# A change to a kernel

A Trainium2 kernel in raw Bass. Each change is traced through the code before it is run; then its result is given, and at the end why.

## The inputs

From the reference program:

~~~python
D_MODEL = 1024
BATCH = 1
SEQ = 256
DEPTH = 2
BRANCH_WIDTH = 512
N_BRANCHES = 3
SWA_Q_HEADS = 8
SWA_KV_HEADS = 2
SWA_GROUP = SWA_Q_HEADS // SWA_KV_HEADS
SWA_HEAD_DIM = BRANCH_WIDTH // SWA_Q_HEADS
WINDOW = 128
N_BUCKETS = 32
MAX_DISTANCE = 128
CONV_CHANNELS = BRANCH_WIDTH
CONV_WIDTH = 31
MLA_HEADS = 8
MLA_Q_RANK = 256
MLA_KV_RANK = 128
MLA_NOPE_DIM = 64
MLA_ROPE_DIM = 32
MLA_V_DIM = BRANCH_WIDTH // MLA_HEADS
ROPE_THETA = 10000.0
Q_BLOCK = 128
D_FF = 4 * D_MODEL
EPS = 1e-6
NEG_INF = -1e30
IN_SPLIT_SIZES = (
    SWA_Q_HEADS * SWA_HEAD_DIM,
    SWA_KV_HEADS * SWA_HEAD_DIM,
    SWA_KV_HEADS * SWA_HEAD_DIM,
    2 * CONV_CHANNELS,
    MLA_Q_RANK,
    MLA_KV_RANK,
    MLA_ROPE_DIM,
    N_BRANCHES * D_MODEL,
)
IN_COLS = sum(IN_SPLIT_SIZES)
IN_SPLIT_POINTS = tuple(sum(IN_SPLIT_SIZES[: i + 1]) for i in range(len(IN_SPLIT_SIZES) - 1))
DEPTH_2 = 1
GRID_W = 64
CTX_LEN = 256
H_RET = 4
RET_DK = 128
RET_DV = 128
RET_W = H_RET * RET_DV
def setup_inputs(seed=0):
    out = dict(first_inputs(seed))
    for name, value in second_inputs(seed + 1).items():
        if name != "x":
            out[name + "_2"] = value
    return out
def setup_inputs(seed=0):
    import zlib
    import numpy as np
    out = dict(_drawn_inputs(seed))
    spreads = {}
    factors = {'swa_sinks': 5.902,
     'g_q_norm': 4.025,
     'g_kv_norm': 3.303,
     'b_conv_ln': 3.579,
     'norm_mix_post_2': 4.203,
     'norm_ffn_post_2': 6.246,
     'gdn_a_log_2': 2.812,
     'ret_gn_w_2': 4.008,
     'gdn_norm_w_2': 4.677}
    for name, (base, spread) in spreads.items():
        noise = np.random.default_rng([zlib.crc32(name.encode()), seed]).standard_normal(out[name].shape)
        drawn = base * np.exp(spread * noise) if base else spread * noise
        out[name] = jnp.asarray(drawn.astype(out[name].dtype))
    for name, factor in factors.items():
        out[name] = (out[name] * factor).astype(out[name].dtype)
    return out
~~~

## The kernel

This version passes the check below. Parts that the changes do not touch are left out, as marked.

~~~python
from contextlib import ExitStack
import numpy as np
import concourse.bass as bass
import concourse.mybir as mybir
ALU = mybir.AluOpType
ACT = mybir.ActivationFunctionType
AX = mybir.AxisListType
F32 = mybir.dt.float32
I32 = mybir.dt.int32
F32R = mybir.dt.float32r
P = 128
D = 1024
T = 256
KT = D // P
LAYERS = 2
# ... lines 16 to 19 left out
N_BUCKETS = 32
FF_TILES = 32
SEG = ((0, 128), (128, 384))
CHUNK = 4096
SLOTS = 4
MOD_CHUNKS = 12
LAYER_CHUNKS = 32
MIX_CHUNKS = 16
RH = 4
C = 128
EXPERTS = 64
ROUTED_SCALE = 2.5
TILE = 32
HEAVY, MIDDLE = 8, 26
# ... lines 34 to 36 left out
WHOLE_UNITS = HEAVY + (MIDDLE - HEAVY) // 2
MIXED_UNITS = LIGHT // 2
UNITS = WHOLE_UNITS + MIXED_UNITS
LIGHT_SLOT = WHOLE_UNITS * P
# ... lines 41 to 47 stand in the diff
        return [("main", u, 0, P)]
    if u < WHOLE_UNITS:
        r = HEAVY + 2 * (u - HEAVY)
        return [("main", r, 0, 64), ("main", r + 1, 64, 64)]
    j = u - WHOLE_UNITS
    light, spare = (LIGHT_SLOT + 64 * j) % P, (SPARE_SLOT + 64 * j) % P
# ... lines 54 to 57 left out
def unit_order():
    groups = {"1": list(range(HEAVY)), "2": list(range(HEAVY, WHOLE_UNITS)), "x": list(range(WHOLE_UNITS, UNITS))}
    return [groups[size].pop(0) for size in UNIT_SIZES]
ORDER_OF_UNITS = unit_order()
assert sorted(ORDER_OF_UNITS) == list(range(UNITS)) and UNITS % 2 == 0
def entries():
    out = [(-1, "main", EXPERTS)]
    for i, u in enumerate(ORDER_OF_UNITS):
        for kind, r, _, _ in unit_parts(u):
            out.append((i, kind, r))
    return out
ENTRIES = entries()
# ... lines 70 to 79 stand in the diff
for _name, _n in (("g_mix", 8), ("g_mlp", 8), ("g_q", 2), ("g_kv", 1), ("w_dw", 4 * CONV_W), ("b_dw", 4),
                  ("g_ln", 4), ("b_ln", 4), ("sinks", 8)):
# ... lines 82 to 92 left out
CP = {}
# ... lines 94 to 98 left out
    CP[_name] = _at
# ... lines 100 to 102 left out
ARENA = 28160
def tables():
# ... lines 105 to 112 left out
    half = N_BUCKETS // 2
# ... lines 114 to 125 left out
    for n in range(7):
        b = 1 << n
        pair = (i[:, None] // (2 * b)) == (i[None, :] // (2 * b))
# ... lines 129 to 133 left out
    put("row", np.tile(i[None, :].astype(np.float32), (P, 1)))
# ... lines 135 to 151 left out
def build(nc, stream, experts, params_once, params_layer, consts, positions, ctx_t, x_t, small, wt_rows, out):
    with ExitStack() as ctx:
        def sb(name, shape, dt=F32):
            return ctx.enter_context(nc.sbuf_tensor(name, shape, dt))
        def sem(name):
            return ctx.enter_context(nc.semaphore(name))
        ps = ctx.enter_context(nc.psum_tensor("ps", [P, 8, 512], F32))
        mem_at = -(-nc.sbuf_base // 32) * 32
        mem = sb("mem", [P, SLOTS * CHUNK + ARENA])
        arena = mem[:, SLOTS * CHUNK:]
        def placed(name, at_, dims, dt=F32R):
            return nc.alloc_sbuf_tensor_at(name, [P, *dims], dt, offset=mem_at + 4 * at_)
        xT = sb("xT", [P, KT, T])
        cst_at = -(-nc.sbuf_base // 32) * 32
# ... lines 166 to 211 left out
        bias_at = -(-nc.sbuf_base // 32) * 32
        bias = sb("bias", [P, HEADS, 384])
        rope_at = -(-nc.sbuf_base // 32) * 32
# ... lines 215 to 234 left out
        def T_(name, n=None, start=0):
            return cst[:, CP[name] + start:CP[name] + start + n]
# ... lines 237 to 239 left out
            return lay_all[:, l, LP[name] + k:LP[name] + k + 1]
        s_load = sem("inputs_loaded")
# ... lines 242 to 248 stand in the diff
        v_chain = sem("vector_step")
        a_chain = sem("scalar_step")
# ... lines 251 to 294 left out
        class Step:
            def __init__(self, eng, s):
                self.eng, self.s, self.n = eng, s, 0
            def __call__(self, ins):
                self.n += 1
                ins.then_inc(self.s, 1)
                self.eng.wait_ge(self.s, self.n)
            def restart(self):
                self.eng.sem_clear(self.s)
# ... lines 304 to 306 left out
        def pair(name):
            return ps[:, bank_of(name), :].rearrange("p (h t) -> p h t", h=2)
        def wait_free(eng, name, l):
            eng.wait_ge(free[bank_of(name)], at(l, BANK_PAIRS, PAIR_AT[name] // 2 + 1))
        def wait_read(eng, name, l):
            eng.wait_ge(free[bank_of(name)], at(l, BANK_PAIRS, PAIR_AT[name] // 2 + 2))
        def wait_full(eng, name, l):
# ... lines 314 to 316 left out
        NCHUNK = MOD_CHUNKS + LAYERS * LAYER_CHUNKS + MIX_CHUNKS
# ... lines 318 to 345 left out
        def store_bias(sp):
            sp.wait_ge(s_bc, 6)
            rows = bias_rows.rearrange("(q g) h k -> q (g h) k", g=QG)
            for j in range(QG):
                for i in range(6):
                    src = bias_tile(i)[N_BUCKETS * j:N_BUCKETS * (j + 1), :]
                    if i < 2:
                        q0 = 4 * (QG * i + j)
                        dst = rows[q0:q0 + 4, :, 0:128].rearrange("q g k -> g q k")
                        sp.dma_start(dst, src.rearrange("p (q k) -> p q k", q=4)).then_inc(s_bs, 16)
                    else:
                        q0 = 2 * (QG * (i - 2) + j)
                        dst = rows[q0:q0 + 2, :, 128:384].rearrange("q g k -> g q k")
                        sp.dma_start(dst, src.rearrange("p (q k) -> p q k", q=2)).then_inc(s_bs, 16)
        def load_bias(sp):
            sp.wait_ge(s_bs, 16 * 6 * QG)
            sp.dma_start(bias[:, :, :], bias_rows).then_inc(s_bl, 16)
# ... lines 363 to 410 left out
        merged2 = carve(14084, KT, T)
        mo = carve(16132, KT, T)
# ... lines 413 to 430 stand in the diff
        hid = carve(27696, 256)
        token_row = carve(2564, T)
        silu_g = carve(24328, 256)
        hidT = carve(24584, 2, 2, P)
        rw = carve(25096, 8, 2, 64)
        table = carve(26120, 2, UNITS)
        token_of = carve(26200, P)
        rank_expert = carve(26328, 64).bitcast(I32)
        spare_rows = rw[:, 7, :, :].rearrange("p a b -> p (a b)")[:, 0:3 * SPARE_BLOCKS].bitcast(I32).rearrange("p (c b) -> p c b", c=3)
        token_id = carve(26392, 2)
        scr = [work[0:EXPERTS, 64 * n:64 * n + 64] for n in range(2)]
        loads = work[:, 128:192]
        place = work[:, 192:320].rearrange("p (t e) -> p t e", t=2)
# ... lines 444 to 447 left out
        part = [work[0:EXPERTS, 620 + n:621 + n] for n in range(4)]
# ... lines 449 to 452 left out
        weight8_hi, weight8_lo = (rw[:, 6, n, 32:48] for n in range(2))
        slot = work[:, 672:688].rearrange("p (t j) -> p t j", t=2)
# ... lines 455 to 460 stand in the diff
        y_sum, y_scale = token_of[:, 0:4], token_of[:, 4:6]
        y_norm = mem[:, 3 * CHUNK:3 * CHUNK + 2048].rearrange("p (t n) -> p t n", t=2)
        def C2(name, n=C, start=0):
            o = CP[name] - CP_FIRST + start
# ... lines 465 to 519 left out
        assert len(F2_AT) == len(F2)
        full2 = [sem(f"result_full_{b}") for b in range(8)]
        free2 = [sem(f"result_free_{b}") for b in range(8)]
        events = {name: sem(name) for name in (
# ... lines 524 to 532 stand in the diff
            "ret_exps", "exponents",
            "last", "relative", "decays",
            "gq_exp", "gates_ready_2",
            "router_exp",
            "mod_rows", "mod_turned", "x_out", "vector_step_2",
# ... lines 538 to 558 stand in the diff
        unit_entries = [[n for n, e in enumerate(ENTRIES) if e[0] == i] for i in range(UNITS)]
        for i in range(UNITS):
            gate_up_at.append(gate_up_at[-1] + len(unit_entries[i]))
            down_at.append(down_at[-1] + 2 * len(unit_entries[i]))
        def gate_up_count(i):
# ... lines 564 to 581 stand in the diff
            return F2_AT[name] % 8
        def bank2(name, *dims):
# ... lines 584 to 588 left out
        def got(eng, name):
            eng.wait_ge(full2[b2(name)], F2_AT[name] // 8 + 1)
        def read(eng, name):
            eng.sem_inc(free2[b2(name)], 1)
# ... lines 593 to 598 left out
        def second_tensor(pe):
# ... lines 600 to 607 left out
            def take():
                c = chunk_at[0]
                chunk_at[0] += 1
                pe.wait_ge(landed[c % SLOTS], 16 * (c // SLOTS + 1))
# ... lines 612 to 683 left out
            def turned(name, src):
                room(pe, name)
                for h in range(4):
                    mm = nc.tensor.transpose(bank2(name)[:, h * P:(h + 1) * P], src(h), T_("ident", P))
# ... lines 688 to 881 left out
            def squares_part(first):
                def part(k):
# ... lines 884 to 890 left out
            stats("fnorm", squares_part(14), KT, T)
# ... lines 892 to 909 stand in the diff
            for t in range(2):
# ... lines 911 to 914 left out
            z.then_inc(E_("tables_full"), 1)
            for t in range(2):
                for n in range(2):
                    for j in range(4):
# ... lines 919 to 926 stand in the diff
                    z.then_inc(E_("gate_up_done"), 1)
            shared_in(0, 0, KT)
            pe.wait_ge(E_("routing"), 1)
            sel = [rw[:, 1, t, :] for t in range(2)]
# ... lines 931 to 936 left out
            mm(ps[:, 3, 192:256], C2("strict_f"), sel[1], start=False, stop=True).then_inc(E_("tables_full"), 1)
            shared_in(1, 0, 4)
            pe.wait_ge(E_("routing"), 2)
            mm(ps[0:64, 2, 0:2], C2("strict_f")[0:64, 0:64], spare_n[0:64, :], start=True, stop=True).then_inc(E_("tables_full"), 1)
            def shared_turn(t):
                pe.wait_ge(E_("expert_hidden_ready"), t + 1)
                for k in range(2):
                    z = nc.tensor.transpose(ps[:, t, k * P:(k + 1) * P], hid_shared[t][:, k * P:(k + 1) * P], T_("ident", P))
                z.then_inc(E_("hidden_turned"), 1)
            shared_in(1, 4, 6)
            pe.wait_ge(E_("routing"), 3)
            mm(ps[:, 2, 64:256], ones[0:64, :], own_parts, start=True, stop=True)
            mm(ps[:, 2, 256:320], expert_id[0:64, 0, :], by_rank, start=True, stop=True)
            mm(ps[:, 2, 320:320 + SPARE_BLOCKS], expert_id[0:64, 1, :], by_spare, start=True, stop=True).then_inc(E_("tables_full"), 1)
# ... lines 951 to 959 stand in the diff
                        z = mm(wide(ACC + 2 * t + n), hidT[:, t, k, :], weights_out(0, k, n), start=(k == 0), stop=(k == 1))
            z.then_inc(E_("down_done"), 1)
            pe.wait_ge(E_("routing"), 6)
# ... lines 963 to 1006 stand in the diff
                pe.wait_ge(E_("expert_hidden_ready"), i + 3)
                for k in range(2):
                    z = nc.tensor.transpose(ps[:, GU, k * P:(k + 1) * P], hid[:, k * P:(k + 1) * P], T_("ident", P))
                z.then_inc(E_("hidden_turned"), 1)
            def down(i):
                pe.wait_ge(E_("hidden_copied"), i + 3)
                if i:
                    pe.wait_ge(E_("y_by_vector"), 2 * i)
                for n in unit_entries[i]:
                    out_wait(pe, n)
                for half in range(2):
                    for k in range(2):
                        for j, n in enumerate(unit_entries[i]):
                            r = rows_of(i, j)
                            z = mm(wide(Y + half, r), hidT[:, 0, k, r.start:r.stop], weights_out(n, k, half), start=(k == 0), stop=(k == 1))
                            if k == 1:
                                z.then_inc(E_("down_done"), 1)
            def combine(i):
                pe.wait_ge(E_("gives_ready"), i + 1)
                for half in range(2):
                    pe.wait_ge(E_("y_by_vector"), 2 * i + half + 1)
                    for t in range(2):
                        for n, y in enumerate((y_hi, y_lo)):
# ... lines 1030 to 1052 stand in the diff
                    if k in (0, 4):
                        pe.wait_ge(E_(("y_by_scalar", "y_by_vector")[t]), 2 * UNITS + k // 4 + 1)
                    z = nc.tensor.transpose(ps[:, k // 2, (k % 2) * T + t * P:(k % 2) * T + (t + 1) * P], y_norm[:, t, k * P:(k + 1) * P], T_("ident", P))
                if k % 2 == 1:
                    z.then_inc(E_("turned"), 1)
# ... lines 1058 to 1061 left out
        def second_scalar(act):
            link = Step(act, E_("scalar_step_2"))
            A = nc.scalar.activation
            for i in range(4):
                act.wait_ge(s_end, 4 * (LAYERS - 1) + i + 1)
                A(sq_x[:, 2 * i:2 * i + 2, :], xT[:, 2 * i:2 * i + 2, :], ACT.Square).then_inc(E_("squares"), 1)
# ... lines 1068 to 1070 left out
            def copy_mod(i):
# ... lines 1072 to 1074 left out
                nc.scalar.copy(mod_row(i), bank2(f"m{i}")).then_inc(E_("mod_rows"), 1)
# ... lines 1076 to 1080 left out
            for i in range(4):
                act.wait_ge(E_("x_steps"), i + 1)
                A(sq2[:, 2 * i:2 * i + 2, 0:T], xT[:, 2 * i:2 * i + 2, :], ACT.Square).then_inc(E_("squares"), 1)
# ... lines 1084 to 1113 left out
            def conv_input(name, dst, dims):
                got(act, name)
                nc.scalar.copy(dst, bank2(name, dims)).then_inc(E_("conv_inputs"), 1)
# ... lines 1117 to 1268 left out
            for i in range(4):
                got(act, f"wo{i}")
                A(sq_post[:, 2 * i:2 * i + 2, :], bank2(f"wo{i}", 2), ACT.Square, scale=0.5).then_inc(E_("squares"), 1)
            act.wait_ge(E_("mean_squares"), 12)
            A(stat3[:, 0:T], stat3[:, 0:T], ACT.Sqrt).then_inc(E_("roots"), 1)
            for i in range(4):
                act.wait_ge(E_("x_steps"), i + 5)
                A(sq_post[:, 2 * i:2 * i + 2, :], xT[:, 2 * i:2 * i + 2, :], ACT.Square).then_inc(E_("squares"), 1)
# ... lines 1277 to 1284 left out
        def experts_scalar(act, link):
            A = nc.scalar.activation
            act.wait_ge(E_("tables_full"), 1)
# ... lines 1288 to 1294 stand in the diff
                    act.wait_ge(E_("expert_hidden_ready"), t)
                A(silu_g, ps[:, t, 0:256], ACT.Silu).then_inc(E_("silu_done"), 1)
            def copy_hidden(dst, bank, n):
                act.wait_ge(E_("hidden_turned"), n)
# ... lines 1299 to 1319 stand in the diff
                        act.wait_ge(E_("combined"), i)
                    nc.scalar.copy(y_hi[:, 512 * half:512 * half + 512], ps[:, 2 + half, :]).then_inc(E_("y_by_scalar"), 1)
            A(token_of[:, 6:7], ones[:, 0:1], ACT.Sqrt)
# ... lines 1323 to 1329 stand in the diff
            A(y_scale, y_scale, ACT.Sqrt).then_inc(E_("roots"), 1)
            act.wait_ge(E_("roots"), 14)
            for half in range(2):
                A(y_norm[:, 0, 512 * half:512 * half + 512], ps[:, 4 + half, :], ACT.Identity, scale=y_scale[:, 0:1]).then_inc(E_("y_by_scalar"), 1)
        l2 = [a.rearrange("p h d -> p (h d)") for a in [gkt[:, h, :, :] for h in range(4)] + [gvt[:, h, :, :] for h in range(2)]]
        rowb = [carve(27432 + 128 * n, C) for n in range(2)]
        distm = [carve(27688 + 128 * n, C) for n in range(2)]
# ... lines 1337 to 1357 stand in the diff
            sp.wait_ge(s_out, 32)
        def spare_loads(pool):
            rows = experts.rearrange("e p (c n) -> (e p c) n", c=3)
            last = (EXPERTS + 1) * P * 3 - 1
# ... lines 1362 to 1380 stand in the diff
            cp, red = nc.vector.tensor_copy, nc.vector.tensor_reduce
            def inv(a, src, n):
# ... lines 1383 to 1708 left out
            for n, nm in enumerate(("wr", "wg")):
                for i in range(4):
# ... lines 1711 to 1713 left out
                    got(dve, name)
                    link(stt(m if n == 0 else g, g, 1.0, bank2(name, 2), ALU.add, ALU.mult))
# ... lines 1716 to 1721 stand in the diff
                for k in range(2):
# ... lines 1723 to 1752 left out
            for t in range(2):
# ... lines 1754 to 1766 left out
                ssum = rw[:, 5, t, 32:33]
                link(red(ssum, wt[:, t, :], AX.X, ALU.add))
# ... lines 1769 to 1778 stand in the diff
            ts(token_row[:, 0:P], row, 1.0, None, ALU.add)
            ts(token_row[:, P:T], row, 129.0, None, ALU.add)
            cp(expert_id[E, 0, :], C2("col", 1)[E].broadcast_to([EXPERTS, P]))
            link(ts(expert_id[E, 1, :], C2("col", 1)[E].broadcast_to([EXPERTS, P]), -1000.0, None, ALU.add))
            dve.wait_ge(E_("tables_full"), 2)
# ... lines 1784 to 1804 left out
            dve.sem_inc(E_("routing"), 1)
# ... lines 1806 to 1808 left out
            def hidden(dst, src, bank, weight, n):
                dve.wait_ge(E_("silu_done"), n)
                if weight is None:
                    tt(dst, src, ps[:, bank, 256:512], ALU.mult).then_inc(E_("expert_hidden_ready"), 1)
# ... lines 1813 to 1819 stand in the diff
            ts(scr[0][:, 0:SPARE_BLOCKS], row[E, 0:SPARE_BLOCKS], spare_at, None, ALU.is_ge)
            ts(by_spare, row[E, 0:SPARE_BLOCKS], part[1], None, ALU.is_lt)
            link(ts(part[2], spare_at, float(BLOCK), float(SPARE_SLOT), ALU.mult, ALU.add))
            link(tt(by_spare, by_spare, scr[0][:, 0:SPARE_BLOCKS], ALU.mult))
# ... lines 1824 to 1831 stand in the diff
            link(ts(spare_f[:, 0, :], ps[:, 2, 320:320 + SPARE_BLOCKS], 1000.0, float(3 * P), ALU.add, ALU.mult))
            ts(p3, C2("col", 1), 3.0, None, ALU.mult)
            link(cp(all_parts, ps[:, 2, 64:256].rearrange("p (v e) -> p v e", v=3)))
            for c in (2, 1, 0):
                z = ts(spare_f[:, c, :], spare_f[:, 0, :], p3, float(c), ALU.add, ALU.add)
            link(z)
# ... lines 1838 to 1844 stand in the diff
            link(tt(rw[:, 3, :, :], rw[:, 3, :, :], both(2), ALU.mult))
            link(stt(place, place, 1.0, rw[:, 3, :, :], ALU.add, ALU.add))
            link(tt(place, place, bi, ALU.mult))
# ... lines 1848 to 1873 left out
            dve.sem_inc(E_("routing"), 1)
            dve.wait_ge(E_("tables_full"), 5)
# ... lines 1876 to 1878 left out
            for first in (LIGHT_SLOT, SPARE_SLOT):
                for j in range(2):
                    at_ = first + 64 * j
                    r = slice(at_ % P, at_ % P + 64)
                    n = len(range(WHOLE_UNITS + j, UNITS, 2))
# ... lines 1884 to 1901 stand in the diff
                ts(give[i % 2][:, :], token_row, table[:, 0, q:q + 1], None, ALU.is_equal).then_inc(E_("gives_ready"), 1)
                for half in range(2):
                    dve.wait_ge(E_("y_by_scalar"), 2 * i + half + 1)
                    o = slice(512 * half, 512 * half + 512)
                    tt(y_lo[:, o], ps[:, 2 + half, :], y_hi[:, o].bitcast(F32), ALU.subtract).then_inc(E_("y_by_vector"), 1)
# ... lines 1907 to 1912 left out
            for half in range(2):
                ts(y_norm[:, 1, 512 * half:512 * half + 512], ps[:, 6 + half, :], y_scale[:, 1:2], None, ALU.mult).then_inc(E_("y_by_vector"), 1)
            for k in range(KT):
                dve.wait_ge(E_("turned"), 4 + k // 2 + 1)
# ... lines 1917 to 1921 left out
        def _(sp):
            sp.dma_start(lay_all[:, :, :], params_layer).then_inc(s_lay, 16)
            for n in range(2):
                sp.dma_start(xT[:, 4 * n:4 * n + 4, :], x_t[:, 4 * n:4 * n + 4, :]).then_inc((s_x, s_x2)[n], 16)
            sp.dma_start(slot_raw[0][:, 0:2048], stream[ORDER[0], :, 0:2048]).then_inc(s_first, 16)
            sp.dma_start(slot_raw[0][:, 2048:], stream[ORDER[0], :, 2048:]).then_inc(landed[0], 16)
            sp.dma_start(pos_i[:, :], positions).then_inc(s_load, 16)
            sp.dma_start(cst[:, :], consts[:, 0:CP_FIRST]).then_inc(s_load, 16)
            sp.dma_start(vec[:, :], params_once).then_inc(s_load, 16)
            for i, chunk in enumerate(ORDER):
                if i == 0:
                    continue
                sp.wait_ge(used[i % SLOTS], i // SLOTS + 1)
                sp.dma_start(slot_raw[i % SLOTS][:, :], stream[chunk]).then_inc(landed[i % SLOTS], 16)
# ... lines 1936 to 1940 left out
        def _(pool):
            spare_loads(pool)
        @block.tensor
        def _(pe):
# ... lines 1945 to 2059 left out
                        mm = nc.tensor.transpose(ps[:, T_BANK + n % 2, s * P:(s + 1) * P], probs[:, n % 3, s * P:(s + 1) * P], T_("ident", P))
# ... lines 2061 to 2200 left out
        def _(act):
# ... lines 2202 to 2342 left out
        def _(dve):
            link = Step(dve, v_chain)
            tt, ts, stt = nc.vector.tensor_tensor, nc.vector.tensor_scalar, nc.vector.scalar_tensor_tensor
# ... lines 2346 to 2406 left out
            for l in range(LAYERS):
# ... lines 2408 to 2454 left out
                def wide(a, n):
                    return a.rearrange("p (o t) -> p o t", o=1).broadcast_to([32, n, T])
# ... lines 2457 to 2641 left out
    S = 2064
# ... lines 2643 to 2653 left out
def arrays_of(i):
# ... lines 2655 to 2664 left out
    down = np.concatenate([a["w_down_2"][0], a["w_sh_down_2"]])
# ... lines 2666 to 2668 left out
    experts = np.concatenate([gu, dn], 2)
# ... lines 2670 to 2707 left out
~~~

## The check

Each version is built for the chip and then run in the instruction-level simulator with its race detector on. The run must end, and the outputs must be finite and agree with the reference within bounds. A version can fail by a data race, a semaphore race, a deadlock, NaN or inf, wrong values, a read of memory that it has not written, or a refusal by the build. The simulator fills memory that was never written with NaN and refuses most reads of bytes that still belong to an earlier tile. The race detector takes semaphore waits and drains, with what follows from them, as order. Queue order serves between TensorE's matmuls and transposes, except in the row-tile case below; on another engine it does not order a compute instruction's write after an earlier compute instruction's read, whatever the distance. It also counts as data races, when nothing orders them, two engines on one PSUM bank and 32-partition quadrant, reads included; two matmuls from different row tiles of one tiling mode into one bank and quadrant; and two Pool instructions in which different Q7 cores both read or both write the same 16 partitions, the cores being counted from each operand's start partition. A wait on an engine's compute instruction covers its earlier compute instructions. Most reads of SBUF or PSUM bytes last written under another tensor's name are refused, padding included.

## Change 1, to the kernel above

~~~diff
--- before.py
+++ after.py
@@ -41,7 +41,9 @@
 SPARE_SLOT = LIGHT_SLOT + LIGHT * TILE
 assert SPARE_BLOCKS == 2 * MIXED_UNITS and LIGHT % 2 == 0 and SPARE_SLOT % 64 == 0
 PIECE = 2048
-MAIN_RING = 10
+MAIN_RING = 11
+PLACE_PAIRS = ((0, 1), (2, 3), (4, 5), (7, 8), (9, 10))
+LATE_PLACE = 6
 SPARE_RING = 2
 def unit_parts(u):
     if u < HEAVY:
@@ -70,10 +72,31 @@
 def pieces():
     out = []
     for i in range(-1, UNITS):
-        for c in range(3):
-            out += [(n, c) for n, e in enumerate(ENTRIES) if e[0] == i and e[1] == "main"]
+        for kind in ("gate_up", "down"):
+            out += [(n, kind) for n, e in enumerate(ENTRIES) if e[0] == i and e[1] == "main"]
     return out
 PIECES = pieces()
+assert PIECES[:2] == [(0, "gate_up"), (0, "down")]
+def piece_places():
+    users = [[] for _ in range(MAIN_RING)]
+    out = {}
+    def last_use(a):
+        if not users[a]:
+            return -1
+        n, kind = users[a][-1]
+        return 2 * ENTRIES[n][0] + 2 + (kind == "down")
+    def other(a):
+        return next((sum(pair) - a for pair in PLACE_PAIRS if a in pair), None)
+    for n, kind in PIECES:
+        if kind == "gate_up":
+            places = min(PLACE_PAIRS, key=lambda p: (max(last_use(a) for a in p), p))
+        else:
+            places = (min(range(MAIN_RING), key=lambda a: (last_use(a), -(last_use(other(a)) if other(a) is not None else 999), a)),)
+        out[n, kind] = (places, [users[a][-1] for a in places if users[a]], sum(out[u][0][0] == places[0] for u in out))
+        for a in places:
+            users[a].append((n, kind))
+    return out
+PLACE_OF = piece_places()
 SPARES = [n for n, e in enumerate(ENTRIES) if e[1] == "spare"]
 LP = {}
 _at = 0
@@ -242,7 +265,7 @@
         s_lay = sem("layer_params_loaded")
         s_first = sem("first_half_chunk_landed")
         s_x2 = sem("x_second_half_loaded")
-        landed = [sem(f"chunk_landed_{s}") for s in range(SLOTS)]
+        landed = [sem(f"chunk_or_rows_landed_{s}") for s in range(SLOTS)]
         used = [sem(f"chunk_used_{s}") for s in range(SLOTS)]
         full = [sem(f"bank_full_{b}") for b in range(2)]
         free = [sem(f"bank_free_{b}") for b in range(2)]
@@ -413,18 +436,19 @@
         oh = carve(18180, 2, RH, C)
         stat3 = carve(8964, 2 * T)
         h2T = carve(2820, KT, T)
-        main_at = [PIECE * n for n in range(6)] + [SLOTS * CHUNK + 4872 + PIECE * n for n in range(4)]
+        main_at = [PIECE * n for n in range(6)] + [3 * CHUNK + PIECE] + [SLOTS * CHUNK + 4872 + PIECE * n for n in range(4)]
         main_place = [placed(f"expert_main_{n}", a, [PIECE], F32) for n, a in enumerate(main_at)]
+        main_pair = {p: placed(f"expert_main_{p[0]}_{p[1]}", main_at[p[0]], [CHUNK], F32) for p in PLACE_PAIRS}
         spare_in = [placed(f"spare_in_{n}", SLOTS * CHUNK + 13064 + CHUNK * n, [CHUNK], F32) for n in range(2)]
         spare_out = [placed(f"spare_out_{n}", SLOTS * CHUNK + a, [PIECE], F32) for n, a in enumerate((21256, 384))]
-        xg = [mem[:, 3 * CHUNK + 2048 * n:3 * CHUNK + 2048 * (n + 1)].rearrange("p (k s) -> p k s", k=KT) for n in range(2)]
+        xg = [mem[:, 3 * CHUNK + 1024 * n:3 * CHUNK + 1024 * (n + 1)].rearrange("p (k s) -> p k s", k=KT) for n in range(2)]
         own_slot = placed("own_slot", 3 * CHUNK, [16, P])
         in_unit = placed("in_unit", 3 * CHUNK + 2048, [16, 3, UNITS])
         match = mem[:, 3 * CHUNK + 2048:3 * CHUNK + 3072].rearrange("p (t j e) -> p t j e", t=2, j=8)
         work = mem[:, 3 * CHUNK + 3400:3 * CHUNK + 4096]
-        h2_hi = [nc.alloc_sbuf_tensor_at(f"h2_rounded_{t}", [P, D], F32R, offset=bias_at + 4096 * t) for t in range(2)]
-        h2_lo = [nc.alloc_sbuf_tensor_at("h2_rest_0", [P, D], F32R, offset=bias_at + 8192), placed("h2_rest_1", SLOTS * CHUNK + 23304, [D])]
-        pick = [nc.alloc_sbuf_tensor_at(f"pick_{n}", [P, 2, 256], F32R, offset=at_) for n, at_ in enumerate((rope_at, cst_at + 4 * CP["causal"]))]
+        h2_rows = nc.dram_tensor("h2_rows", (T, D), F32, kind="Internal").ap()
+        rows_in = [nc.alloc_sbuf_tensor_at(f"rows_in_{n}", [P, D], F32, offset=bias_at + 4096 * n) for n in range(3)]
+        rows_in.append(placed("rows_in_3", SLOTS * CHUNK + 23304, [D], F32))
         give = [nc.alloc_sbuf_tensor_at(f"give_{n}", [P, T], F32R, offset=at_) for n, at_ in enumerate((csil_w_at, cst_at + 4 * CP["causal"] + 2048))]
         y_hi = placed("y_rounded", SLOTS * CHUNK + 2824, [D])
         y_lo = placed("y_rest", SLOTS * CHUNK + 3848, [D])
@@ -455,6 +479,8 @@
         slot_table = rw[:, 3, :, :].rearrange("p a b -> p (a b)")[:, 0:2 * UNITS].rearrange("p (v q) -> p v q", v=2)
         slot_i, unit_i = (rw[:, 6, n, 0:16].bitcast(I32) for n in range(2))
         expert_id = rw[:, 5:7, :, :].rearrange("p v a b -> p v (a b)")
+        row_f = rw[:, 4, 0, 0:UNITS]
+        row_id = rw[:, 5, 0, 0:UNITS].bitcast(I32)
         spare_f = rw[:, 4, :, :].rearrange("p a b -> p (a b)")[:, 0:3 * SPARE_BLOCKS].rearrange("p (c b) -> p c b", c=3)
         all_parts = match.rearrange("p t j e -> p (t j e)")[:, 512:704].rearrange("p (v e) -> p v e", v=3)
         hid_shared = [hid, carve(27440, 256)]
@@ -524,9 +550,9 @@
             "squares", "pairs_summed", "modulated", "unit_squares", "heads_ready",
             "decay_ready", "ret_keys_scaled", "ret_scores", "ret_scores_decayed",
             "spread", "level_mask", "inverse", "u_copied", "rhs", "w_copied", "spread_q", "vnew", "queries", "tail", "heads_normed", "branch_inputs", "merged2",
-            "tables_full", "turned", "gathered", "gate_up_half", "gate_up_done", "hidden_turned", "down_done",
-            "combined", "h2_rounded", "silu_done", "gathered_copied", "hidden_copied", "y_by_scalar",
-            "h2_rest", "routing", "expert_hidden_ready", "picks_ready", "gives_ready", "y_by_vector",
+            "tables_full", "turned", "gathered", "gate_up_done", "hidden_turned", "down_done",
+            "combined", "rows_copied", "rows_stored", "silu_done", "gathered_copied", "hidden_copied", "y_by_scalar",
+            "routing", "expert_hidden_ready", "gives_ready", "y_by_vector",
             "scalar_step_2", "loads2",
             "mean_squares", "roots", "x_steps", "normed", "copied", "pads_clear", "conv_inputs",
             "convs", "decay_exps",
@@ -538,21 +564,24 @@
         )}
         main_landed = [sem(f"expert_landed_{n}") for n in range(MAIN_RING)]
         spare_in_landed = [sem(f"spare_in_landed_{n}") for n in range(SPARE_RING)]
+        rows_landed, chunks_counted = landed, 16 * (NCHUNK // SLOTS)
         spare_out_landed = [sem(f"spare_out_landed_{n}") for n in range(SPARE_RING)]
         gate_up_at, down_at = [1, 2], [1]
-        def main_at_ring(n, c):
-            return PIECES.index((n, c)) % MAIN_RING
-        def main_wait(pe, n, c):
-            pe.wait_ge(main_landed[main_at_ring(n, c)], 16 * (PIECES.index((n, c)) // MAIN_RING + 1))
-        def in_wait(pe, n, c):
+        def main_buffer(n, kind):
+            places = PLACE_OF[n, kind][0]
+            return main_pair[places] if kind == "gate_up" else main_place[places[0]]
+        def main_wait(pe, n, kind):
+            places, _, earlier = PLACE_OF[n, kind]
+            pe.wait_ge(main_landed[places[0]], 16 * (earlier + 1))
+        def in_wait(pe, n):
             if ENTRIES[n][1] == "main":
-                main_wait(pe, n, c)
-            elif c == 0:
+                main_wait(pe, n, "gate_up")
+            else:
                 m = SPARES.index(n)
                 pe.wait_ge(spare_in_landed[m % SPARE_RING], 32 * (m // SPARE_RING + 1))
         def out_wait(pe, n):
             if ENTRIES[n][1] == "main":
-                main_wait(pe, n, 2)
+                main_wait(pe, n, "down")
             else:
                 m = SPARES.index(n)
                 pe.wait_ge(spare_out_landed[m % SPARE_RING], 16 * (m // SPARE_RING + 1))
@@ -564,18 +593,13 @@
             return gate_up_at[i + 2]
         def down_count(i, n):
             return down_at[i + 1] - (1 - n) * len(unit_entries[i])
-        def main_free(eng, n, c):
-            at_ = PIECES.index((n, c))
-            if at_ < MAIN_RING:
-                return
-            m, used_by = PIECES[at_ - MAIN_RING]
-            i = ENTRIES[m][0]
-            if used_by == 2:
-                eng.wait_ge(E_("down_done"), down_count(i, 1) if m else 1)
-            elif used_by == 1 or m == 0:
-                eng.wait_ge(E_("gate_up_done"), gate_up_count(i) if m else 2)
-            else:
-                eng.wait_ge(E_("gate_up_half"), gate_up_count(i) - 2)
+        def main_free(eng, n, kind):
+            for m, used_by in PLACE_OF[n, kind][1]:
+                i = ENTRIES[m][0]
+                if used_by == "down":
+                    eng.wait_ge(E_("down_done"), down_count(i, 1) if m else 1)
+                else:
+                    eng.wait_ge(E_("gate_up_done"), gate_up_count(i) if m else 2)
         def E_(name):
             return events[name]
         def b2(name):
@@ -892,18 +916,17 @@
             for b in range(8):
                 pe.wait_ge(free2[b], (len(F2) - b + 7) // 8)
             experts_tensor(pe)
-        def gather_bank(g, i):
-            return 1 if g else (1, 0, 2, 3)[i]
+        def rows_bank(i, half):
+            return 1 if i else (1, 0)[half]
         def experts_tensor(pe):
             mm = nc.tensor.matmul
             ones_m = ones[:, :]
             GU, XG, Y, ACC = 0, 1, 2, 4
             def weights_in(n, k):
-                if ENTRIES[n][1] == "spare":
-                    return spare_in[SPARES.index(n) % SPARE_RING][:, :].rearrange("p (m k c) -> p k m c", m=4, k=KT)[:, k]
-                return main_place[main_at_ring(n, k // 4)][:, :].rearrange("p (m k c) -> p k m c", m=4, k=4)[:, k % 4]
+                whole = main_buffer(n, "gate_up") if ENTRIES[n][1] == "main" else spare_in[SPARES.index(n) % SPARE_RING]
+                return whole[:, :].rearrange("p (m k c) -> p k m c", m=4, k=KT)[:, k]
             def weights_out(n, k, half):
-                place = main_place[main_at_ring(n, 2)] if ENTRIES[n][1] == "main" else spare_out[SPARES.index(n) % SPARE_RING]
+                place = main_buffer(n, "down") if ENTRIES[n][1] == "main" else spare_out[SPARES.index(n) % SPARE_RING]
                 return place[:, :].rearrange("p (m k c) -> p k m c", m=8, k=2)[:, k, 4 * half:4 * half + 4]
             def wide(b, rows=slice(0, P)):
                 return ps[rows, b, :].rearrange("p (m c) -> p m c", m=4)
@@ -919,8 +942,7 @@
                         z = nc.tensor.transpose(ps[:, ACC + 2 * t + n, j * P:(j + 1) * P], h2T[:, 4 * n + j, t * P:(t + 1) * P], T_("ident", P))
                     z.then_inc(E_("turned"), 1)
             def shared_in(t, first, last):
-                for c in range(2):
-                    main_wait(pe, 0, c)
+                main_wait(pe, 0, "gate_up")
                 for k in range(first, last):
                     z = mm(wide(t), h2T[:, k, t * P:(t + 1) * P], weights_in(0, k), start=(k == 0), stop=(k == KT - 1))
                 if last == KT:
@@ -951,9 +973,9 @@
             shared_in(1, 6, KT)
             shared_turn(0)
             shared_turn(1)
-            main_wait(pe, 0, 2)
+            main_wait(pe, 0, "down")
             pe.wait_ge(E_("hidden_copied"), 2)
-            pe.wait_ge(E_("h2_rest"), 4)
+            pe.wait_ge(E_("rows_copied"), 4)
             for t in range(2):
                 for n in range(2):
                     for k in range(2):
@@ -963,44 +985,27 @@
             for j in range(16):
                 z = mm(ps[:, 3, 0:3 * UNITS], own_slot[:, j, :], in_unit[:, j, :, :].rearrange("p v q -> p (v q)"), start=(j == 0), stop=(j == 15))
             z.then_inc(E_("tables_full"), 1)
-            pe.wait_ge(E_("routing"), 7)
-            nc.tensor.transpose(ps[0:UNITS, 2, 0:P], table[:, 0, :], T_("ident", P)).then_inc(E_("tables_full"), 1)
-            pe.wait_ge(E_("routing"), 8)
-            groups = UNITS // 2
-            def token_rows(g):
-                pe.wait_ge(E_("gathered_copied"), 4 * g)
-                for j in range(2):
-                    q = ORDER_OF_UNITS[2 * g + j]
-                    z = mm(ps[:, XG, j * P:(j + 1) * P], T_("ident", P)[0:UNITS, q:q + 1].broadcast_to([UNITS, P]), token_of[0:UNITS, :], start=True, stop=True)
-                z.then_inc(E_("tables_full"), 1)
-            def gather(g, i):
-                if i == 0:
-                    pe.wait_ge(E_("picks_ready"), g + 1)
-                elif g:
-                    pe.wait_ge(E_("gathered_copied"), 4 * g + i)
-                for j in range(2):
-                    k = 2 * i + j
-                    for n, h2 in enumerate((h2_hi, h2_lo)):
-                        for t in range(2):
-                            z = mm(ps[:, gather_bank(g, i), 256 * j:256 * j + 256], h2[t][:, k * P:(k + 1) * P], pick[g % 2][:, t, :],
-                                   start=(n == 0 and t == 0), stop=(n == 1 and t == 1))
+            def turn_rows(i, half):
+                if half == 0:
+                    pe.wait_ge(rows_landed[i % 4], chunks_counted + 16 * (i // 4 + 1))
+                if i:
+                    pe.wait_ge(E_("gathered_copied"), 2 * i + half)
+                for j in range(4):
+                    k = 4 * half + j
+                    z = nc.tensor.transpose(ps[:, rows_bank(i, half), j * P:(j + 1) * P], rows_in[i % 4][:, k * P:(k + 1) * P], T_("ident", P))
                 z.then_inc(E_("gathered"), 1)
             def rows_of(i, j):
                 _, _, first, width = unit_parts(ORDER_OF_UNITS[i])[j]
                 return slice(first, first + width)
             def gate_up(i):
-                g, o = i // 2, (i % 2) * P
-                pe.wait_ge(E_("gathered_copied"), 4 * g + 4)
+                pe.wait_ge(E_("gathered_copied"), 2 * i + 2)
                 pe.wait_ge(E_("hidden_copied"), 2 + i)
+                for n in unit_entries[i]:
+                    in_wait(pe, n)
                 for k in range(KT):
-                    if k % 4 == 0:
-                        for n in unit_entries[i]:
-                            in_wait(pe, n, k // 4)
                     for j, n in enumerate(unit_entries[i]):
                         r = rows_of(i, j)
-                        z = mm(wide(GU, r), xg[g % 2][:, k, o + r.start:o + r.stop], weights_in(n, k), start=(k == 0), stop=(k == KT - 1))
-                        if k == 3:
-                            z.then_inc(E_("gate_up_half"), 1)
+                        z = mm(wide(GU, r), xg[i % 2][:, k, r.start:r.stop], weights_in(n, k), start=(k == 0), stop=(k == KT - 1))
                         if k == KT - 1:
                             z.then_inc(E_("gate_up_done"), 1)
             def turn(i):
@@ -1030,23 +1035,18 @@
                             z = mm(ps[:, ACC + 2 * t + half, :], give[i % 2][:, t * P:(t + 1) * P], y[:, 512 * half:512 * half + 512],
                                    start=False, stop=True, skip_group_check=True)
                 z.then_inc(E_("combined"), 1)
-            token_rows(0)
-            for i in range(4):
-                gather(0, i)
-            token_rows(1)
+            for half in range(2):
+                turn_rows(0, half)
             for i in range(UNITS):
-                g = i // 2 + 1
                 gate_up(i)
-                if g < groups:
-                    gather(g, 2 * (i % 2))
+                if i + 1 < UNITS:
+                    turn_rows(i + 1, 0)
                 if i:
                     combine(i - 1)
                 turn(i)
-                if g < groups:
-                    gather(g, 2 * (i % 2) + 1)
+                if i + 1 < UNITS:
+                    turn_rows(i + 1, 1)
                 down(i)
-                if i % 2 == 1 and g + 1 < groups:
-                    token_rows(g + 1)
             combine(UNITS - 1)
             for k in range(KT):
                 for t in range(2):
@@ -1288,7 +1288,7 @@
             A(rw[:, 0, :, :], ps[:, 2, 0:P].rearrange("p (t e) -> p t e", t=2), ACT.Exp, scale=-1.0).then_inc(E_("router_exp"), 1)
             for i in range(4):
                 act.wait_ge(E_("turned"), i + 1)
-                nc.scalar.copy(h2_hi[i // 2][:, 512 * (i % 2):512 * (i % 2) + 512], ps[:, 4 + i, :]).then_inc(E_("h2_rounded"), 1)
+                nc.scalar.copy(rows_in[2 + i // 2][:, 512 * (i % 2):512 * (i % 2) + 512], ps[:, 4 + i, :]).then_inc(E_("rows_copied"), 1)
             for t in range(2):
                 act.wait_ge(E_("gate_up_done"), t + 1)
                 if t:
@@ -1299,21 +1299,20 @@
                 nc.scalar.copy(dst, ps[:, bank, 0:256].rearrange("p (k s) -> p k s", k=2)).then_inc(E_("hidden_copied"), 1)
             for t in range(2):
                 copy_hidden(hidT[:, t, :, :], t, t + 1)
-            def copy_gathered(g, i):
-                act.wait_ge(E_("gathered"), 4 * g + i + 1)
-                nc.scalar.copy(xg[g % 2][:, 2 * i:2 * i + 2, :], ps[:, gather_bank(g, i), :].rearrange("p (k s) -> p k s", k=2)).then_inc(E_("gathered_copied"), 1)
-            for i in range(4):
-                copy_gathered(0, i)
+            def copy_gathered(i, half):
+                act.wait_ge(E_("gathered"), 2 * i + half + 1)
+                nc.scalar.copy(xg[i % 2][:, 4 * half:4 * half + 4, :], ps[:, rows_bank(i, half), :].rearrange("p (k s) -> p k s", k=4)).then_inc(E_("gathered_copied"), 1)
+            for half in range(2):
+                copy_gathered(0, half)
             for i in range(UNITS):
-                g = i // 2 + 1
                 act.wait_ge(E_("gate_up_done"), gate_up_count(i))
                 act.wait_ge(E_("expert_hidden_ready"), i + 2)
                 A(silu_g, ps[:, 0, 0:256], ACT.Silu).then_inc(E_("silu_done"), 1)
-                if g < UNITS // 2:
-                    copy_gathered(g, 2 * (i % 2))
+                if i + 1 < UNITS:
+                    copy_gathered(i + 1, 0)
                 copy_hidden(hidT[:, 0, :, :], 0, i + 3)
-                if g < UNITS // 2:
-                    copy_gathered(g, 2 * (i % 2) + 1)
+                if i + 1 < UNITS:
+                    copy_gathered(i + 1, 1)
                 for half in range(2):
                     act.wait_ge(E_("down_done"), down_count(i, half))
                     if i:
@@ -1323,7 +1322,7 @@
             act.wait_ge(E_("combined"), UNITS)
             for t in range(2):
                 for half in range(2):
-                    z = A(xg[1].rearrange("p k s -> p (k s)")[:, 1024 * t + 512 * half:1024 * t + 512 * half + 512], ps[:, 4 + 2 * t + half, :], ACT.Square,
+                    z = A(mem[:, 3 * CHUNK + 2048 + 1024 * t + 512 * half:3 * CHUNK + 2560 + 1024 * t + 512 * half], ps[:, 4 + 2 * t + half, :], ACT.Square,
                           accum_out=y_sum[:, 2 * t + half:2 * t + half + 1])
             z.then_inc(E_("squares"), 1)
             act.wait_ge(E_("mean_squares"), 14)
@@ -1337,21 +1336,22 @@
         def sync_tail(sp):
             for s in range(SLOTS):
                 sp.wait_ge(used[s], NCHUNK // SLOTS + 1)
-            def load(row, n, c):
-                at_ = main_at_ring(n, c)
-                place = main_place[at_][:, :]
-                if c == 2:
-                    return sp.dma_start(place, row[:, CHUNK:]).then_inc(main_landed[at_], 16)
-                half = row[:, 0:CHUNK].rearrange("p (m h n) -> p h m n", m=4, h=2)[:, c]
-                return sp.dma_start(place.rearrange("p (m n) -> p m n", m=4), half).then_inc(main_landed[at_], 16)
-            for c in range(3):
-                load(experts[EXPERTS], 0, c)
+            def load(row, n, kind):
+                part = row[:, 0:CHUNK] if kind == "gate_up" else row[:, CHUNK:]
+                sp.dma_start(main_buffer(n, kind)[:, :], part).then_inc(main_landed[PLACE_OF[n, kind][0][0]], 16)
+            for _, kind in PIECES[:2]:
+                load(experts[EXPERTS], 0, kind)
+            for t in range(2):
+                sp.wait_ge(E_("rows_copied"), 2 * t + 2)
+                sp.dma_start(h2_rows[t * P:(t + 1) * P, :], rows_in[2 + t][:, :]).then_inc(E_("rows_stored"), 16)
             sp.wait_ge(E_("routing"), 4)
-            for n, c in PIECES[3:]:
+            for n, kind in PIECES[2:]:
                 r = ENTRIES[n][2]
                 e = sp.value_load(rank_expert[0:1, r:r + 1], min_val=0, max_val=EXPERTS - 1)
-                main_free(sp, n, c)
-                load(experts[bass.ds(e, 1), :, :].rearrange("a p n -> (a p) n"), n, c)
+                main_free(sp, n, kind)
+                if PLACE_OF[n, kind] == ((LATE_PLACE,), [], 0):
+                    sp.wait_ge(E_("routing"), 7)
+                load(experts[bass.ds(e, 1), :, :].rearrange("a p n -> (a p) n"), n, kind)
             for half in range(2):
                 sp.wait_ge(E_("x_out"), half + 1)
                 sp.dma_start(out[:, 4 * half:4 * half + 4, :], xT[:, 4 * half:4 * half + 4, :]).then_inc(s_out, 16)
@@ -1362,19 +1362,38 @@
             def load(dst, c, r, s):
                 pool.indirect_dma_start(dst, None, rows, bass.IndirectOffsetOnAxis(ap=spare_rows[:, c, r:r + 1], axis=0),
                                         bounds_check=last, oob_is_err=False).then_inc(s, 16)
-            pool.wait_ge(E_("routing"), 5)
-            for m in range(0, len(SPARES), 2):
-                i = ENTRIES[SPARES[m]][0]
-                if m:
-                    before = ENTRIES[SPARES[m - 1]][0]
-                    pool.wait_ge(E_("gate_up_done"), gate_up_count(before))
+            def spare_ins(m):
                 for j in range(2):
                     for c in range(2):
                         load(spare_in[j][:, PIECE * c:PIECE * (c + 1)], c, ENTRIES[SPARES[m + j]][2], spare_in_landed[j])
-                if m:
-                    pool.wait_ge(E_("down_done"), down_count(before, 1))
+            def spare_outs(m):
                 for j in range(2):
                     load(spare_out[j][:, :], 2, ENTRIES[SPARES[m + j]][2], spare_out_landed[j])
+            def fetch_rows(i):
+                q = ORDER_OF_UNITS[i]
+                if i >= 4:
+                    pool.wait_ge(E_("gathered"), 2 * (i - 4) + 2)
+                pool.indirect_dma_start(rows_in[i % 4][:, :], None, h2_rows, bass.IndirectOffsetOnAxis(ap=row_id[:, q:q + 1], axis=0),
+                                        bounds_check=T - 1, oob_is_err=False).then_inc(rows_landed[i % 4], 16)
+            pool.wait_ge(E_("routing"), 5)
+            spare_ins(0)
+            spare_outs(0)
+            pool.wait_ge(E_("rows_stored"), 32)
+            pool.wait_ge(E_("routing"), 8)
+            for i in range(5):
+                fetch_rows(i)
+            m = 0
+            for i in range(UNITS):
+                spares = len(unit_entries[i]) == 4
+                m += 2 * spares
+                if spares and m < len(SPARES):
+                    pool.wait_ge(E_("gate_up_done"), gate_up_count(i))
+                    spare_ins(m)
+                if i + 5 < UNITS:
+                    fetch_rows(i + 5)
+                if spares and m < len(SPARES):
+                    pool.wait_ge(E_("down_done"), down_count(i, 1))
+                    spare_outs(m)
         def second_vector(dve):
             link = Step(dve, E_("vector_step_2"))
             tt, ts, stt = nc.vector.tensor_tensor, nc.vector.tensor_scalar, nc.vector.scalar_tensor_tensor
@@ -1716,6 +1735,9 @@
                     read(dve, name)
                     if n:
                         tt(m, m, g, ALU.add).then_inc(E_("merged2"), 1)
+            for n in range(2):
+                z = nc.vector.memset(rows_in[n][:, :], 0.0)
+            link(z)
             for i in range(4):
                 got(dve, f"wo{i}")
                 dve.wait_ge(E_("squares"), i + 10)
@@ -1769,10 +1791,6 @@
                 link(nc.vector.reciprocal(ssum, ssum))
                 link(ts(wt[:, t, :], wt[:, t, :], ssum, ROUTED_SCALE, ALU.mult, ALU.mult))
             dve.sem_inc(E_("routing"), 1)
-            def rest_h2(i):
-                dve.wait_ge(E_("h2_rounded"), i + 1)
-                o = slice(512 * (i % 2), 512 * (i % 2) + 512)
-                tt(h2_lo[i // 2][:, o], ps[:, 4 + i, :], h2_hi[i // 2][:, o].bitcast(F32), ALU.subtract).then_inc(E_("h2_rest"), 1)
             row, E = C2("row"), slice(0, EXPERTS)
             ts(token_id[:, 0:1], C2("col", 1), 1.0, None, ALU.add)
             ts(token_id[:, 1:2], C2("col", 1), 129.0, None, ALU.add)
@@ -1813,7 +1831,6 @@
                 else:
                     stt(dst, src, weight, ps[:, bank, 256:512], ALU.mult, ALU.mult).then_inc(E_("expert_hidden_ready"), 1)
             hidden(hid_shared[0], silu_g, 0, None, 1)
-            rest_h2(0)
             dve.wait_ge(E_("tables_full"), 3)
             link(cp(spare_at, ps[0:EXPERTS, 2, 0:1]))
             link(tt(part[1], spare_at, spare_n[E, 0:1], ALU.add))
@@ -1824,8 +1841,6 @@
             link(tt(part[2], part[2], part[3], ALU.subtract))
             link(ts(own_parts[:, 128:192], T_("ident", P)[E, 0:64], part[2], None, ALU.mult))
             dve.sem_inc(E_("routing"), 1)
-            rest_h2(1)
-            rest_h2(2)
             dve.wait_ge(E_("tables_full"), 4)
             link(cp(rank_expert, ps[:, 2, 256:320]))
             dve.sem_inc(E_("routing"), 1)
@@ -1838,7 +1853,6 @@
             link(cp(spare_rows, spare_f))
             dve.sem_inc(E_("routing"), 1)
             hidden(hid_shared[1], silu_g, 1, None, 2)
-            rest_h2(3)
             both = lambda v: all_parts[:, v:v + 1, :].broadcast_to([P, 2, EXPERTS])
             link(tt(rw[:, 3, :, :], place, both(1), ALU.is_ge))
             tt(place, place, both(0), ALU.add)
@@ -1884,18 +1898,12 @@
                     z = cp(table[r, :, WHOLE_UNITS + j:UNITS:2], slot_table[r, :, at_ // P:at_ // P + n])
             link(z)
             dve.sem_inc(E_("routing"), 1)
-            dve.wait_ge(E_("tables_full"), 6)
-            cp(token_of[0:UNITS, :], ps[0:UNITS, 2, 0:P]).then_inc(E_("routing"), 1)
-            def picks(g):
-                dve.wait_ge(E_("tables_full"), 7 + g)
-                for t in range(2):
-                    z = ts(pick[g % 2][:, t, :], ps[:, 1, 0:256], token_id[:, t:t + 1], None, ALU.is_equal)
-                z.then_inc(E_("picks_ready"), 1)
-            picks(0)
+            link(ts(row_f, table[:, 0, :], 0.5, 1e4, ALU.is_lt, ALU.mult))
+            link(stt(row_f, table[:, 0, :], -1.0, row_f, ALU.add, ALU.add))
+            link(cp(row_id, row_f))
+            dve.sem_inc(E_("routing"), 1)
             for i in range(UNITS):
                 q = ORDER_OF_UNITS[i]
-                if i % 2 == 0 and i // 2 + 1 < UNITS // 2:
-                    picks(i // 2 + 1)
                 hidden(hid, silu_g, 0, table[:, 1, q:q + 1], i + 3)
                 if i >= 2:
                     dve.wait_ge(E_("combined"), i - 1)
~~~

### Trace

1. Hunks in order.
- `MAIN_RING` goes from 10 to 11; `PLACE_PAIRS` and `LATE_PLACE = 6` are new.
- `pieces()` now lists whole gate_up parts and then down parts; `piece_places()` assigns places, earlier users and a count.
- `landed` is renamed and later also counts row fetches.
- `main_at` gains place 6 at `3 * CHUNK + PIECE`; `main_pair` is new; each `xg` halves to 1024 words; `h2_rows` in DRAM and four `rows_in` tiles replace `h2_hi`, `h2_lo` and `pick`.
- `row_f` and `row_id` are placed in `rw`.
- Events: `gate_up_half`, `h2_rounded`, `h2_rest` and `picks_ready` go; `rows_copied` and `rows_stored` come.
- `main_wait`, `in_wait`, `out_wait` and `main_free` are rewritten.
- PE: the pick matmuls become `turn_rows` transposes (banks 1 and 0), and the loop follows units instead of pairs of units.
- ACT: copies into `rows_in[2..3]`, `copy_gathered` per unit, Square scratch addressed through `mem` instead of `xg[1]`.
- SP: stores of the rows and new main loads, with a wait on `routing` 7 for place 6.
- Pool: `fetch_rows` between the spare loads.
- DVE: memset of `rows_in[0..1]`, `rest_h2` and `picks` removed, `row_id` computed.

2. Rows through DRAM. PE transposes token half t and column half n into bank `ACC + 2 * t + n`, that is bank 4+i with i = 2t+n. ACT copies bank 4+i to `rows_in[2 + i // 2]`, so tile 2+t holds tokens 128t onward. SP waits `rows_copied` 2, stores tile 2, waits 4, stores tile 3. Pool waits `rows_stored` 32, which is both full completions. The DRAM read after write and the reuse of tiles 2 and 3 are both ordered.

3. Row indices. Is an empty slot safe? The table holds token+1, or 0 if empty. `row_f` is 1e4 for an entry below 0.5, then `table - 1 + row_f`: 9999 for an empty slot, beyond `T - 1`, and skipped through `oob_is_err=False`. Skipped rows keep zeros (tiles 0 and 1, memset) or h2 rows (tiles 2 and 3), and their give entry is 0, so they stay finite and weightless. The widest index tile is `UNITS` = 8 + 9 + 19 = 36 if `LIGHT` is 38 (its line is left out), which fits the 64 words.

4. Row slots. `fetch_rows(4)` waits `gathered` 2, meaning `turn_rows(0, 1)` is finished. In the loop, `fetch_rows(i + 5)` waits `gathered` 2i+4, which PE reaches in iteration i. `landed[i % 4]` stands at 16·(92 // 4) = 368 after the chunks (the 12 + 64 + 16 chunks divide by 4), and each row fetch adds 16; PE waits 384, 400 and so on. A slot's next fetch starts only after PE consumed the last one, so two fetches never share a count in flight. Slot 0's first half chunk counts on `s_first`, while its second half counts 16, so 368 holds there too.

5. Removed PE waits on `routing` 7 and 8. `down(0)` writes banks 2 and 3, which DVE had read for its tables. The order now passes through Pool: it waits `routing` 8 before any fetch, and PE waits for the fetched row in `turn_rows(0, 0)`. That chain covers DVE's earlier reads. Banks 0 and 1 for unit 0 are free after `hidden_copied` 2.

6. Pool waits against PE. A mixed unit i makes Pool wait `gate_up_done`, refill inputs, fetch row i+5, then wait `down_done`. PE's gate_up(i) needs rows already fetched and spares already loaded, and down(i) needs spare_out loaded for unit i earlier. No cycle appears.

7. `piece_places` by hand. Piece (0, "gate_up"): all `last_use` are -1, so the pair with least tuple, (0, 1), is taken, and `last_use` of 0 and 1 becomes 2·(-1)+2+0 = 0. Piece (0, "down"): the key is `(last_use(a), -(last_use(other(a)) if other(a) is not None else 999), a)`. Places 0 and 1 give a first term 0. Places 2 to 5 and 7 to 10 give (-1, 1, a). Place 6 is in no pair, so `other(6)` is None and its key is (-1, -999, 6). The minimum is place 6. So `PLACE_OF[0, "down"]` is `((6,), [], 0)`.

8. Which code guards that load? The wait `sp.wait_ge(E_("routing"), 7)` sits in the loop over `PIECES[2:]`. The shared expert's pieces are loaded by `for _, kind in PIECES[:2]: load(experts[EXPERTS], 0, kind)`, before any routing wait. After it, any other piece at place 6 has an earlier user, so the equality never holds and the guard never fires. The only order before this DMA is `used[s]`, the release of the chunk slots.

9. What else lies in place 6? It covers words 3·4096+2048 to 3·4096+4096. `match` is at +2048 to +3072, `in_unit` starts at +2048, and `work` spans +3400 to +4096. `scr`, `loads`, `place`, `part` and `slot` are all slices of `work`, which DVE writes and reads during routing, as in `link(stt(place, place, 1.0, rw[:, 3, :, :], ALU.add, ALU.add))` and `ts(scr[0][:, 0:SPARE_BLOCKS], ...)`. `all_parts` lies in `match`.

10. Does anything order the DMA with those accesses? Its completion is counted on `main_landed[6]`, which only PE awaits, at `main_wait(pe, 0, "down")` after both `shared_turn` calls. `scr` and `part` are written before DVE's third routing increment, and PE's `routing` 3 wait stands ahead of that `main_wait`, so DVE cannot have learned of the DMA by then. SP waits on no DVE routing step before issuing it. So the DMA write and DVE's accesses are unordered. PE's own later read of place 6 for the shared down projection also meets `place` and `all_parts` writes by DVE, and bytes last written under `mem` rather than `expert_main_6`.

11. Remaining places. Pairs are contiguous: 7 to 10 step by 2048 from 16384+4872. A down piece at place a shares `main_landed[a]` only with pieces overlapping that place, so counts do not mix. The final Square scratch covers place 6 after `combined` reaches `UNITS`, when PE has read every weight. The early memset of `rows_in[0..1]` on the bias bytes cannot be fully checked, as the other users' lines are left out.

12. Forecast: place 6 goes to the shared down weights, loaded without the wait, over the routing scratch. The unordered DMA write against DVE is present on every schedule and is met first, in the routing phase. Should it not be reported, the read under another name or wrong shared-expert values would follow.

Verdict before the run: it fails with a data race (chance of passing: 4 in 100).

### Result

The version failed with a data race.

~~~text
RaceCondition: Single-core race (core 0)
WRITE(mem) without proper synchronization with prior op WRITE(expert_main_6_69) that updates expert_landed_6 to 16, but this WRITE only waited on expert_landed_6 >= 0. The prior op is SDMA packets on HWDGE queue of SP (qSPDynamicHW) engines 0,1,2,3,4,5,6,7,8,9,10,11,12,13,14,15 (#125 on engine 0).
Prior Instruction I-318 :  SP DMACopy out=[dt.float32@expert_main_6_69_set:[[2048, 128], [1, 2048]]] in=[dt.float32@in_experts_set+50335744:[[6144, 128], [1, 2048]]] queue=qSPDynamicHW mode=Copy oob_is_err=True cce_op=AluOpType.bypass single_packet=False ant_dge_precooked=True  update:S[expert_landed_6]+=16
Current Instruction I-18969 : DVE TensorCopy wait:S[tables_full]>=2 out=[dt.float32@mem_set+16304:[[44544, 64], [1, 1]]] in=[dt.float32@ps_set+1536:[[4096, 64], [1, 1]]] 
~~~

## Trying a fix

Steps 7 to 10 found it. I-318 is the shared down load into `expert_main_6`. I-18969 writes `mem` word 16304, which is 3·4096+4016, inside `work` and place 6, having waited on `expert_landed_6 >= 0`. That piece needs a place outside the routing scratch.

~~~diff
--- before.py
+++ after.py
@@ -92,5 +92,6 @@
             places = min(PLACE_PAIRS, key=lambda p: (max(last_use(a) for a in p), p))
         else:
-            places = (min(range(MAIN_RING), key=lambda a: (last_use(a), -(last_use(other(a)) if other(a) is not None else 999), a)),)
+            free_places = [a for a in range(MAIN_RING) if n or a != LATE_PLACE]
+            places = (min(free_places, key=lambda a: (last_use(a), -(last_use(other(a)) if other(a) is not None else 999), a)),)
         out[n, kind] = (places, [users[a][-1] for a in places if users[a]], sum(out[u][0][0] == places[0] for u in out))
         for a in places:
~~~

The shared down piece now takes place 2, whose slot is released before the load. The first down piece of unit 0 gets `((6,), [], 0)`, so the guard on `routing` 7 finally fires, after the printed scratch accesses. That routing step needs only the shared weights, so no deadlock is expected. The counts come from the same table. Left-out users of the bytes under `rows_in`, or of `work` after `routing` 7, could still show a hidden fault. Chance of passing: 79 in 100.

The patched version stopped with an error in the simulator.

~~~text
RuntimeError: Attempt to update semaphore #104 chunk_or_rows_landed_0 in software dma but it must start at 0 and instead its value is 368
~~~

### A second try, on top of the first

The run shows the race on place 6 gone; a second fault that it hid now stops the kernel. `landed` holds 16·(92 // 4) = 368 per slot after the stream chunks, and `fetch_rows` has Pool add to `landed[i % 4]` by software DMA. The simulator demands 0 at that semaphore's first such update. The Trainium skill's DMA page, "DMA: Bandwidth & Descriptors", also asks for 0 at first use. The faulty line is `rows_landed, chunks_counted = landed, 16 * (NCHUNK // SLOTS)`. The four semaphores need a reset after PE's last chunk wait and before the first fetch, and PE may wait on them only after it, since a stale 368 would satisfy 16. DVE, just before the eighth `routing` increment, meets both ends without new semaphores: Pool already waits 8, and PE regains that wait.

~~~diff
--- before.py
+++ after.py
@@ -566,5 +566,5 @@
         main_landed = [sem(f"expert_landed_{n}") for n in range(MAIN_RING)]
         spare_in_landed = [sem(f"spare_in_landed_{n}") for n in range(SPARE_RING)]
-        rows_landed, chunks_counted = landed, 16 * (NCHUNK // SLOTS)
+        rows_landed = landed
         spare_out_landed = [sem(f"spare_out_landed_{n}") for n in range(SPARE_RING)]
         gate_up_at, down_at = [1, 2], [1]
@@ -989,5 +989,5 @@
             def turn_rows(i, half):
                 if half == 0:
-                    pe.wait_ge(rows_landed[i % 4], chunks_counted + 16 * (i // 4 + 1))
+                    pe.wait_ge(rows_landed[i % 4], 16 * (i // 4 + 1))
                 if i:
                     pe.wait_ge(E_("gathered_copied"), 2 * i + half)
@@ -1037,4 +1037,5 @@
                                    start=False, stop=True, skip_group_check=True)
                 z.then_inc(E_("combined"), 1)
+            pe.wait_ge(E_("routing"), 8)
             for half in range(2):
                 turn_rows(0, half)
@@ -1903,4 +1904,6 @@
             link(stt(row_f, table[:, 0, :], -1.0, row_f, ALU.add, ALU.add))
             link(cp(row_id, row_f))
+            for s in rows_landed:
+                dve.sem_clear(s)
             dve.sem_inc(E_("routing"), 1)
             for i in range(UNITS):
~~~

All four semaphores read 0 when Pool first adds to them, and each slot then climbs 16, 32 and so on. The clears follow PE's chunk waits through `tables_full`, and precede PE's row waits through `routing` 8, which DVE raises without needing any row. No deadlock is expected. What remains is a semaphore race if a left-out line elsewhere waits on `landed`, or a fault in the row path, such as the out-of-bounds rows, which has not yet run. Chance of passing: 77 in 100.

The patched version passed the check.

The run confirms both parts: the race on place 6 and the refusal over the value 368 are gone, though the patched version was not run on a chip. Both faults are cured. The clears and PE's wait on `routing` 8 went in together, so neither is proven alone. The patch gives up the running count on `landed` and the removal of that wait; Pool's fetch already waits for the same step. The skill page cited in the second try asks for 0 at the first DMA use, which the chunk loads from SP met; it is the simulator's message that asks for 0 at the first software DMA.

## Why change 1 failed

A write to bytes that a DMA also writes must be ordered after that DMA's completion, or the DMA must be issued after the last use of those bytes; the race message states the first half. Before the change no expert place lay in the upper half of the last slot, so no weight load could meet the scratch.

The second rule is that a semaphore must stand at 0 when a software DMA first updates it. Before the change `landed` counted stream chunks alone, loaded from SP, and Pool's loads had semaphores of their own.

A chip would be harmed by the first fault: weights that land early are overwritten by DVE scratch before PE reads them, and weights that land late overwrite scratch in use (not run). What a chip would do under the second fault is not shown.

The trace in hindsight. The forecast was right about the first fault. Step 7 decided it by working out the tuple keys, with steps 8 to 10 for the guard and the overlap.

Step 4 is where the trace fell short. Its arithmetic for `landed` holds, but it took the running count as usable by Pool's row fetches, and the second run shows that the simulator refuses a software DMA whose first update finds the semaphore at 368 and not at 0. The trace foresaw no such fault.

Step 3 is false in "Skipped rows keep zeros (tiles 0 and 1, memset)": that holds only for units 0 and 1. From unit 4 a skipped row in a reused tile keeps whatever it already held, still finite and weighted 0 by `give`.

The wrong values or misnamed read that step 12 named as fallback did not show in the patched version, where the shared down piece no longer uses place 6. Step 11's doubt about the early memset of `rows_in[0..1]` was not borne out by the run that passed.

To carry over. When a change assigns buffers by a computed key and guards one late-free place with a special wait, work out the first picks by hand and check that the place's first user passes through the guarded loop. When it reuses a semaphore, check its value at the first software DMA that updates it.
